# A change to a kernel

A Trainium2 kernel in Tile for eight cores. Each change is traced through the code before it is run; then its result is given, and at the end why.

## The inputs

From the reference program:

~~~python
D_MODEL = 1024
BATCH = 1
SEQ = 4096
DEPTH = 1
MIX_WIDTH = D_MODEL
GLA_HEADS = 4
GLA_WIDTH = MIX_WIDTH // 2
GLA_DV = GLA_WIDTH // GLA_HEADS
GLA_DK = GLA_DV // 2
GLA_QK = GLA_HEADS * GLA_DK
GLA_GATE_RANK = 16
GLA_GATE_NORM = 16.0
GDN_HEADS = 4
GDN_WIDTH = MIX_WIDTH - GLA_WIDTH
GDN_DK = GDN_WIDTH // GDN_HEADS
GDN_DV = GDN_DK
CONV_WIDTH = 4
CHUNK = 64
LN_EPS = 1e-5
RMS_EPS = 1e-6
ALPHA = (2.0 * DEPTH) ** 0.25
BETA_INIT = (8.0 * DEPTH) ** -0.25
IN_SIZES = (
    GLA_QK,
    GLA_QK,
    GLA_WIDTH,
    GLA_GATE_RANK,
    GLA_WIDTH,
    3 * GDN_WIDTH,
    GDN_HEADS,
    GDN_HEADS,
    GDN_WIDTH,
)
IN_COLS = sum(IN_SIZES)
kernel_name = 'hymba_gla_gdn_deepnorm_adaln'
_first_inputs = setup_float32
_narrow_inputs = setup_float32
~~~

The reference program's inputs, by name, type and shape, before any split over the cores:

~~~text
x: bfloat16 [1, 4096, 1024]
c: bfloat16 [1, 1024]
w_ada: bfloat16 [1, 1024, 3072]
b_ada: bfloat16 [1, 3072]
w_in: bfloat16 [1, 1024, 3608]
gla_w_gate_up: bfloat16 [1, 16, 256]
gla_b_gate: bfloat16 [1, 256]
gla_norm_w: bfloat16 [1, 128]
gdn_conv_w: bfloat16 [1, 4, 1536]
gdn_a_log: bfloat16 [1, 4]
gdn_dt_bias: bfloat16 [1, 4]
gdn_norm_w: bfloat16 [1, 128]
w_out: bfloat16 [1, 1024, 1024]
ln_w: bfloat16 [1, 1024]
ln_b: bfloat16 [1, 1024]
~~~

## The kernel

This version passes the check below.

~~~python
import numpy as np
import ml_dtypes
from concourse import bass, mybir
from concourse.libnrt import PhysicalAddress, get_dma_mask_from_physical, logical_to_physical_core_id
from concourse.kernels.custom_comms.mesh import tile_mesh_allgather_device, tile_mesh_alltoall_device
BF = mybir.dt.bfloat16
F32 = mybir.dt.float32
AF = mybir.ActivationFunctionType
OP = mybir.AluOpType
GROUPS = [list(range(8))]
ALPHA = 2.0 ** 0.25
MESH = ("core_a", "core_b", "hbm")
LEVELS = (2, 4, 8, 16, 32, 64)
def input_shard_spec():
    return {"w_ada": (None, None, MESH), "b_ada": (None, MESH)}
def _const_table():
    r = np.arange(128)
    p, f = r[:, None], r[None, :]
    eye = (p == f).astype(np.float32)
    cols = [
        ("I", eye),
        ("TRI", (p <= f).astype(np.float32)),
        ("SU", (p > f).astype(np.float32)),
        ("NEGL", np.where(f >= p, -30000.0, 0.0)),
        ("NEGT", np.where(p > f, -30000.0, 0.0)),
        ("ONES", np.ones((128, 128))),
        ("X1M", eye + ((p % 2 == 1) & (f == p - 1))),
        ("Z1M", eye + ((f % 2 == 1) & (p == f - 1))),
    ]
    for s in LEVELS:
        m = eye + (((p // s) % 2 == 0) & ((f // s) == (p // s) + 1))
        odd = ((r // s) % 2) == 1
        cols.append((f"LM{s}", m[:, odd]))
    cols.append(("E64", (r == 64).astype(np.float32)[:, None]))
    cols.append(("PAD", np.zeros((128, 1))))
    offs, o = {}, 0
    for n, a in cols:
        offs[n] = (o, a.shape[1])
        o += a.shape[1]
    table = np.concatenate([np.asarray(a, np.float32) for _, a in cols], axis=1)
    return table.astype(ml_dtypes.bfloat16), offs
def kernel(tc, ins, outs):
    nc = tc.nc
    out = outs[0]
    table, offs = _const_table()
    table_d = nc.inline_tensor(table, name="const_table")
    flags_np = np.ones((8, 128, 1), np.float32)
    flags_np[0] = 0.0
    flags_d = nc.inline_tensor(flags_np, name="halo_flags")
    pid_sp = nc.sync.partition_id()
    pid_gp = nc.gpsimd.partition_id()
    from contextlib import ExitStack
    es = ExitStack()
    with es:
        cpool = es.enter_context(tc.sbuf_pool(name="consts", bufs=1))
        wpool = es.enter_context(tc.sbuf_pool(name="weights", bufs=1))
        hp = es.enter_context(tc.sbuf_pool(name="half", bufs=1))
        dp = es.enter_context(tc.sbuf_pool(name="dbl", bufs=2))
        psA = es.enter_context(tc.psum_pool(name="psA", bufs=3))
        drp = es.enter_context(tc.tile_pool(name="drp", bufs=1, space=bass.MemoryType.DRAM))
        psB = es.enter_context(tc.psum_pool(name="psB", bufs=3))
        psC = es.enter_context(tc.psum_pool(name="psC", bufs=2))
        cnt = [0]
        def pa(shape=(128, 512), dt=F32):
            cnt[0] += 1
            return psA.tile(list(shape), dt, name=f"pa{cnt[0]}", tag="mm")
        def pb(shape=(128, 512), dt=F32):
            cnt[0] += 1
            return psB.tile(list(shape), dt, name=f"pb{cnt[0]}", tag="mx")
        def pc_(shape=(128, 512), dt=F32):
            cnt[0] += 1
            return psC.tile(list(shape), dt, name=f"pc{cnt[0]}", tag="mc")
        mm = nc.tensor.matmul
        act = nc.scalar.activation
        V = nc.vector
        G = nc.gpsimd
        I32 = mybir.dt.int32
        def bc(ap2, n):
            return ap2.unsqueeze(1).broadcast_to([128, n, ap2.shape[1]])
        def sb(x):
            return x.unsqueeze(2).broadcast_to([128, 4, 128])
        tiny = cpool.tile([128, 128], BF, name="tiny")
        V.memset(tiny[:], 0.0)
        ct = cpool.tile([128, table.shape[1]], BF, name="ct")
        nc.sync.dma_start(out=tiny[0:8, :], in_=ins["c"][0, :].rearrange("(k p) -> k p", p=128))
        nc.scalar.dma_start(out=ct[:, 0:128], in_=table_d[:, 0:128])
        nc.scalar.dma_start(out=tiny[8:11, :], in_=ins["b_ada"][0, :].rearrange("(t p) -> t p", p=128))
        nc.scalar.dma_start(out=tiny[12:60, :], in_=ins["gdn_conv_w"][0].rearrange("j (c p) -> j c p", p=128))
        wada = hp.tile([128, 8, 384], BF, name="wada", tag="scr")
        nc.sync.dma_start(out=wada[:, 0:4], in_=ins["w_ada"][0, 0:512].rearrange("(k p) n -> p k n", p=128))
        nc.sync.dma_start(out=wada[:, 4:8], in_=ins["w_ada"][0, 512:1024].rearrange("(k p) n -> p k n", p=128))
        nw = cpool.tile([128, 2], BF, name="nw")
        def C(n):
            o, w = offs[n]
            return ct[:, o : o + w]
        I = C("I")
        halo = hp.tile([128, 1024], BF, name="halo", tag="attT0")
        G.memset(halo[:], 0.0)
        xs = []
        def load_x(h):
            xt = cpool.tile([128, 2, 1024], BF, name=f"xt{h}")
            xs.append(xt)
            base = pid_sp * 256 + h * 2048
            nc.sync.dma_start(
                out=xt[:], in_=ins["x"][0, bass.ds(base, 256), :].rearrange("(t p) n -> p t n", p=128)
            )
        flag = cpool.tile([128, 1], F32, name="flag")
        for h in range(2):
            hb = (pid_gp * 256 + (h * 2048 + 4093)) % 4096
            G.dma_start(out=halo[4 * h + 1 : 4 * h + 4, :], in_=ins["x"][0, bass.ds(hb, 3), :])
        G.dma_start(out=flag[:], in_=flags_d[bass.ds(pid_gp, 1), :, :].rearrange("a p o -> p (a o)"))
        load_x(0)
        win = ins["w_in"][0].rearrange("(k p) n -> p k n", p=128)
        def wload(name, a, n):
            t = wpool.tile([128, 8, n], BF, name=name, tag=name)
            nc.sync.dma_start(out=t[:], in_=win[:, :, a : a + n])
            return t
        w_k = wload("w_k", 2064, 512)
        nc.sync.dma_start(out=ct[:, 128:], in_=table_d[:, 128:])
        wsm = wpool.tile([128, 8, 128], BF, name="wsm")
        V.memset(wsm[:], 0.0)
        nc.scalar.dma_start(out=wsm[:, :, 0:16], in_=win[:, :, 1024:1040])
        nc.scalar.dma_start(out=wsm[:, :, 32:40], in_=win[:, :, 3088:3096])
        gup = wpool.tile([128, 256], BF, name="gup")
        V.memset(gup[:], 0.0)
        nc.scalar.dma_start(out=gup[0:16, :], in_=ins["gla_w_gate_up"][0])
        nc.scalar.dma_start(out=gup[64:65, :], in_=ins["gla_b_gate"][0:1, :])
        hd = cpool.tile([128, 8], BF, name="hd")
        nc.scalar.dma_start(out=hd[:, 0:4], in_=ins["gdn_a_log"][0, :].partition_broadcast(128))
        nc.scalar.dma_start(out=hd[:, 4:8], in_=ins["gdn_dt_bias"][0, :].partition_broadcast(128))
        w_q = wload("w_q", 1552, 512)
        w_vv = wload("w_vv", 2576, 512)
        w_qkv = [w_q, w_k, w_vv]
        w_gqk = wload("w_gqk", 0, 512)
        w_v = wload("w_v", 512, 512)
        load_x(1)
        nc.scalar.dma_start(out=nw[:, 0:1], in_=ins["gla_norm_w"][0, :].unsqueeze(1))
        nc.scalar.dma_start(out=nw[:, 1:2], in_=ins["gdn_norm_w"][0, :].unsqueeze(1))
        w_og = wpool.tile([128, 2, 8, 512], BF, name="w_og", tag="w_og")
        nc.sync.dma_start(out=w_og[:, 0], in_=win[:, :, 1040:1552])
        nc.sync.dma_start(out=w_og[:, 1], in_=win[:, :, 3096:3608])
        wo = wpool.tile([128, 8, 1024], BF, name="wout")
        nc.sync.dma_start(out=wo[:], in_=ins["w_out"][0].rearrange("(k p) n -> p k n", p=128))
        ptn = pb((128, 128), BF)
        nc.tensor.transpose(out=ptn[:], in_=tiny[:], identity=I)
        tinyT = cpool.tile([128, 64], F32, name="tinyT")
        V.tensor_copy(out=tinyT[:], in_=ptn[:, 0:64])
        c_sb = cpool.tile([128, 8], BF, name="c_sb")
        V.tensor_copy(out=c_sb[:], in_=ptn[:, 0:8])
        convf = tinyT[:, 12:60].rearrange("p (j c) -> p j c", j=4)
        pm = pb()
        for t in range(3):
            for k in range(8):
                mm(pm[:, t : t + 1], lhsT=wada[:, k, t * 128 : (t + 1) * 128], rhs=c_sb[:, k : k + 1],
                   start=(k == 0), stop=(k == 7))
        mod_m = cpool.tile([128, 3], F32, name="mod_m")
        V.tensor_tensor(out=mod_m[:], in0=pm[:, 0:3], in1=tinyT[:, 8:11], op=OP.add)
        mod = cpool.tile([128, 8, 3], F32, name="mod")
        tile_mesh_allgather_device(tc, mod[:], mod_m[:], "R p f -> S p R f", replica_groups=GROUPS)
        dg = wpool.tile([128, 12, 4, 128], BF, name="dg", tag="dg")
        def diag(cs):
            for c in cs:
                for j in range(4):
                    V.tensor_scalar(out=dg[:, c, j, :], in0=I, scalar1=convf[:, j, c : c + 1], scalar2=None, op0=OP.mult)
        nwh = cpool.tile([128, 2], F32, name="nwh")
        V.tensor_scalar(out=nwh[:], in0=nw[:], scalar1=0.5, scalar2=None, op0=OP.mult)
        n1 = {}
        for s in LEVELS[:-1]:
            n1[s] = wpool.tile([128, 8, 128], BF, name=f"n1_{s}")
            G.tensor_copy(out=n1[s][:], in_=bc(I, 8))
        n1[64] = wpool.tile([128, 8, 64], BF, name="n1_64")
        sbd = wpool.tile([128, 2, 2, 2, 128], BF, name="sbd")
        G.memset(sbd[:], 0.0)
        qbd = wpool.tile([128, 2, 2, 256], BF, name="qbd")
        G.memset(qbd[:], 0.0)
        nexpa = cpool.tile([128, 4], F32, name="nexpa")
        act(nexpa[:], hd[:, 0:4], AF.Exp)
        V.tensor_scalar(out=nexpa[:], in0=nexpa[:], scalar1=-1.0, scalar2=None, op0=OP.mult)
        modf = mod[:].rearrange("p r t -> p (r t)")
        sc1 = cpool.tile([128, 8], F32, name="sc1")
        V.tensor_scalar(out=sc1[:], in0=modf[:, 8:16], scalar1=1.0, scalar2=None, op0=OP.add)
        shf = modf[:, 0:8]
        def scale_wout():
            gcol = cpool.tile([128, 8], BF, name="gcol")
            V.tensor_scalar(out=gcol[:], in0=modf[:, 16:24], scalar1=1.0, scalar2=1.0 / ALPHA, op0=OP.add, op1=OP.mult)
            grep_ = hp.tile([128, 1024], BF, name="grep", tag="sil0")
            for n in range(2):
                pg = pc_()
                for q in range(4):
                    mm(pg[:, q * 128 : (q + 1) * 128], lhsT=gcol[:, n * 4 + q : n * 4 + q + 1].broadcast_to([128, 128]),
                       rhs=I, start=True, stop=True)
                act(grep_[:, n * 512 : (n + 1) * 512], pg[:], AF.Copy)
                yield
            for k in range(8):
                V.tensor_tensor(out=wo[:, k, :], in0=wo[:, k, :], in1=grep_[:], op=OP.mult)
                yield
        mhalf = hp.tile([128, 1], F32, name="mhalf")
        G.memset(mhalf[:], -0.5)
        def rsqrt(dst, x, shape):
            G.tensor_tensor(out=dst, in0=x, in1=mhalf[:, 0:1].broadcast_to([128] + list(shape)) if len(shape) == 1 else mhalf[:, 0:1].unsqueeze(1).broadcast_to([128] + list(shape)), op=OP.pow)
        st = [dict(), dict()]
        hTs = [hp.tile([128, 8, 260], BF, name=f"hT{h}") for h in range(2)]
        qkvT = hp.tile([128, 12, 256], BF, name="qkvT")
        glaqk = hp.tile([128, 2, 2, 256], BF, name="glaqk")
        def h_transpose(h):
            xt, hT = xs[h], hTs[h]
            for t in range(2):
                px = pa((128, 8, 128), BF)
                for k in range(8):
                    nc.tensor.transpose(out=px[:, k, :], in_=xt[:, t, k * 128 : (k + 1) * 128], identity=I)
                for k in range(8):
                    o = hT[:, k, 4 + t * 128 : 4 + (t + 1) * 128]
                    if t == 0:
                        V.tensor_scalar(out=o, in0=px[:, k, :], scalar1=sc1[:, k : k + 1], scalar2=shf[:, k : k + 1],
                                        op0=OP.mult, op1=OP.add)
                    else:
                        act(o, px[:, k, :], AF.Identity, bias=shf[:, k : k + 1], scale=sc1[:, k : k + 1])
                yield
            if h == 0:
                ph = pa((128, 8, 8), BF)
                for k in range(8):
                    nc.tensor.transpose(out=ph[:, k, :], in_=halo[:, k * 128 : (k + 1) * 128], identity=I[:, 0:8])
                hh = cpool.tile([128, 8, 8], F32, name="hh")
                V.tensor_tensor(out=hh[:], in0=ph[:], in1=sc1[:].unsqueeze(2).broadcast_to([128, 8, 8]), op=OP.mult)
                V.tensor_tensor(out=hh[:], in0=hh[:], in1=shf.unsqueeze(2).broadcast_to([128, 8, 8]), op=OP.add)
                st[0]["h_last"] = V.tensor_scalar(out=hT[:, :, 0:4], in0=hh[:, :, 0:4], scalar1=flag[:], scalar2=None,
                                                  op0=OP.mult)
                V.tensor_copy(out=hTs[1][:, :, 0:4], in_=hh[:, :, 4:8])
                yield
        def qkv_part(h, order):
            hT = hTs[h]
            pend = []
            def conv(c, r0, r1):
                pc = pa((128, 2, 256))
                for e, r in ((0, r0), (1, r1)):
                    for j in range(4):
                        mm(pc[:, e, :], lhsT=dg[:, c + e, j, :], rhs=r[:, 1 + j : 257 + j],
                           start=(j == 0), stop=(j == 3))
                th = dp.tile([128, 2, 256], BF, name=f"th{h}_{c}", tag="th")
                act(th[:], pc[:], AF.Tanh, scale=0.5)
                V.scalar_tensor_tensor(out=qkvT[:, c : c + 2, :], in0=th[:], scalar=1.0, in1=pc[:],
                                       op0=OP.add, op1=OP.mult)
                if c < 8:
                    sq = hp.tile([128, 2, 256], BF, name=f"sq{h}_{c}", tag=f"sq{c}")
                    G.tensor_tensor(out=sq[:], in0=qkvT[:, c : c + 2, :], in1=qkvT[:, c : c + 2, :], op=OP.mult)
                    st[h][f"sq{c}"] = sq
            for c in order:
                raws = []
                for e in range(2):
                    pr = pa((128, 260))
                    w = w_qkv[c // 4]
                    cc = (c + e) % 4
                    for k in range(8):
                        mm(pr[:], lhsT=w[:, k, cc * 128 : (cc + 1) * 128], rhs=hT[:, k, 0:260], start=(k == 0), stop=(k == 7))
                    raw = dp.tile([128, 260], BF, name=f"raw{h}_{c + e}", tag=f"raw{e}")
                    act(raw[:], pr[:], AF.Copy)
                    raws.append(raw)
                    yield
                    if e == 0 and pend:
                        conv(*pend.pop())
                        yield
                pend.append((c, raws[0], raws[1]))
            conv(*pend.pop())
            yield
        def gqk(h):
            S, hT = st[h], hTs[h]
            for i, o in ((1, 256), (0, 0)):
                pt = pa((128, 2, 256))
                for g in range(2):
                    for k in range(8):
                        mm(pt[:, g, :], lhsT=w_gqk[:, k, o + g * 128 : o + (g + 1) * 128], rhs=hT[:, k, 4:260],
                           start=(k == 0), stop=(k == 7))
                    if g == 0:
                        yield
                act(glaqk[:, i], pt[:], AF.Copy)
                yield
        def vproj(h):
            S, hT = st[h], hTs[h]
            if h == 0:
                vt = hp.tile([128, 2, 512], BF, name="vt0")[:]
            else:
                dgl = wpool.tile([128, 12, 4, 128], BF, name="dgl", tag="dg")[:].rearrange("p a b c -> p (a b c)")
                S["dgl"] = dgl
                vt = dgl[:, 0:1024].rearrange("p (a b) -> p a b", a=2)
            S["vt"] = vt
            for t in range(2):
                pv = pa()
                for k in range(8):
                    mm(pv[:], lhsT=hT[:, k, 4 + t * 128 : 4 + (t + 1) * 128], rhs=w_v[:, k, :], start=(k == 0), stop=(k == 7))
                    if k == 3:
                        yield
                act(vt[:, t, :], pv[:], AF.Copy)
                yield
        def ogproj(h):
            S, hT = st[h], hTs[h]
            if h == 0:
                sil = hp.tile([128, 2, 2, 512], BF, name="sil0", tag="sil0")[:]
            else:
                sil = late["ln"][:, 0:4, :].rearrange("p (a b) n -> p a b n", a=2)
            S["sil"] = sil
            for t in range(2):
                for e in range(2):
                    w = w_og[:, e]
                    po = (pc_ if (h, t, e) == (1, 1, 1) else pa)()
                    for k in range(8):
                        mm(po[:], lhsT=hT[:, k, 4 + t * 128 : 4 + (t + 1) * 128], rhs=w[:, k, :], start=(k == 0), stop=(k == 7))
                        if k in (1, 3, 5):
                            yield
                    th = dp.tile([128, 512], BF, name=f"tg{h}_{e}_{t}", tag="th")
                    act(th[:], po[:], AF.Tanh, scale=0.5)
                    V.scalar_tensor_tensor(out=sil[:, t, e, :], in0=th[:], scalar=1.0, in1=po[:], op0=OP.add, op1=OP.mult)
                    yield
        def small_gates(h):
            S, hT = st[h], hTs[h]
            ps = pa()
            for k in range(8):
                mm(ps[:, 0:256], lhsT=wsm[:, k, :], rhs=hT[:, k, 4:260], start=(k == 0), stop=(k == 7))
            smT = hp.tile([128, 256], BF, name=f"smT{h}", tag="smT")
            act(smT[:], ps[:, 0:256], AF.Identity, bias=C("E64"))
            yield
            pab = pc_((128, 2, 8))
            for t in range(2):
                mm(pab[:, t, :], lhsT=smT[:, t * 128 : (t + 1) * 128], rhs=I[:, 32:40], start=True, stop=True)
            pz = pc_((128, 2, 256))
            for g in range(2):
                mm(pz[:, g, :], lhsT=gup[:, g * 128 : (g + 1) * 128], rhs=smT[:], start=True, stop=True)
            scr = hp.tile([128, 6160], BF, name=f"scr{h}", tag="scr")
            pos = [0]
            def carve(shape, dt):
                n = int(np.prod(shape)) * (2 if dt == F32 else 1)
                ap = scr[:, pos[0] : pos[0] + n]
                pos[0] += n
                assert pos[0] <= 6160
                if dt == F32:
                    ap = ap.bitcast(F32)
                if len(shape) > 1:
                    names = "abcd"[: len(shape)]
                    ap = ap.rearrange("p (" + " ".join(names) + ") -> p " + " ".join(names),
                                      **{k: v for k, v in zip(names, shape)})
                return ap
            az = carve([520], F32)
            b16 = carve([512], F32)
            bl = carve([4, 128], F32)
            e1 = carve([2, 256], BF)
            e2 = carve([2, 256], BF)
            e3 = carve([2, 256], BF)
            e4 = carve([2, 256], BF)
            GT = carve([2, 4, 128], BF)
            S["GT"] = GT
            S["az"] = scr[:, 0:512].rearrange("p (a b c) -> p a b c", a=2, b=2)
            xa = dp.tile([128, 2, 4], F32, name=f"xa{h}", tag="xa")
            V.tensor_tensor(out=xa[:], in0=pab[:, :, 0:4], in1=bc(hd[:, 4:8], 2), op=OP.add)
            tb = dp.tile([128, 2, 4], F32, name=f"tb{h}", tag="tb")
            act(tb[:], pab[:, :, 4:8], AF.Tanh, scale=0.5)
            act(az[:, 0:512], pz[:].rearrange("p g t -> p (g t)"), AF.Abs)
            act(az[:, 512:520], xa[:].rearrange("p t h -> p (t h)"), AF.Abs)
            act(az, az, AF.Exp, scale=-1.0)
            act(az, az, AF.Ln, bias=1.0)
            yield
            sp = dp.tile([128, 8], F32, name=f"sp{h}", tag="sp")
            V.scalar_tensor_tensor(out=sp[:], in0=xa[:].rearrange("p t h -> p (t h)"), scalar=0.0, in1=az[:, 512:520],
                                   op0=OP.max, op1=OP.add)
            gb = dp.tile([128, 2, 4], BF, name=f"gb{h}", tag="gb")
            V.tensor_tensor(out=gb[:], in0=sp[:].rearrange("p (t h) -> p t h", t=2), in1=bc(nexpa[:], 2), op=OP.mult)
            gf = gb[:].rearrange("p t h -> p (t h)")
            gf32 = dp.tile([128, 8], F32, name=f"gf32{h}", tag="gf32")
            V.tensor_copy(out=gf32[:], in_=gf)
            for p in range(8):
                V.tensor_scalar(out=GT[:, p // 4, p % 4, :], in0=C("TRI"), scalar1=gf32[:, p : p + 1], scalar2=None, op0=OP.mult)
            be = dp.tile([128, 2, 4], F32, name=f"be{h}", tag="be")
            V.tensor_scalar(out=be[:], in0=tb[:], scalar1=0.5, scalar2=0.5, op0=OP.mult, op1=OP.add)
            S["be"] = be
            ls = az[:, 0:512]
            V.scalar_tensor_tensor(out=ls, in0=pz[:].rearrange("p g t -> p (g t)"), scalar=0.0, in1=az[:, 0:512],
                                   op0=OP.min, op1=OP.subtract)
            for q in range(4):
                qs = slice(q * 128, (q + 1) * 128)
                V.tensor_tensor_scan(out=b16[:, qs], data0=C("ONES"), data1=ls[:, qs], initial=0.0, op0=OP.mult, op1=OP.add)
            yield
            pd = pc_((128, 3, 8))
            for i, m in enumerate(("TRI", "ONES", "SU")):
                mm(pd[:, i, :], lhsT=C(m), rhs=gf, start=True, stop=True)
            ed = dp.tile([128, 3, 2, 4], F32, name=f"ed{h}", tag="ed")
            act(ed[:].rearrange("p a t h -> p a (t h)"), pd[:], AF.Exp)
            S["ed"] = ed
            S["L"], S["LT"], S["E"] = [], [], []
            for t in range(2):
                pD = pc_((128, 4, 128))
                mm(pD[:], lhsT=I, rhs=bc(C("NEGL"), 4), start=True, stop=False)
                for hh in range(4):
                    mm(pD[:, hh, :], lhsT=GT[:, t, hh, :], rhs=C("SU"), start=False, stop=(hh == 3))
                L = hp.tile([128, 4, 128], BF, name=f"L{h}{t}", tag=f"L{t}")
                act(L[:], pD[:], AF.Exp)
                S["L"].append(L)
                yield
            for t in range(2):
                pT = pc_((128, 4, 128))
                mm(pT[:], lhsT=I, rhs=bc(C("NEGT"), 4), start=True, stop=False)
                mm(pT[:], lhsT=C("SU"), rhs=GT[:, t], start=False, stop=True)
                LT = hp.tile([128, 4, 128], BF, name=f"LT{h}{t}", tag=f"LT{t}")
                act(LT[:], pT[:], AF.Exp)
                S["LT"].append(LT)
                pE = pc_((128, 4, 128))
                mm(pE[:], lhsT=C("ONES"), rhs=GT[:, t], start=True, stop=True)
                Et = hp.tile([128, 4, 128], BF, name=f"E{h}{t}", tag=f"E{t}")
                act(Et[:], pE[:], AF.Exp)
                S["E"].append(Et)
                yield
            b4 = b16.rearrange("p (c t) -> p c t", t=128)
            br = ls.rearrange("p (c t) -> p c t", t=128)
            V.tensor_tensor(out=br, in0=b4, in1=b4[:, :, 63:64].broadcast_to([128, 4, 128]), op=OP.subtract)
            G.tensor_tensor(out=bl, in0=b4[:, :, 127:128].broadcast_to([128, 4, 128]), in1=b4, op=OP.subtract)
            def fl(t):
                return t.rearrange("p g t -> p (g t)")
            act(fl(e2), ls, AF.Exp, scale=-1.0 / 16)
            act(fl(e1), ls, AF.Exp, scale=1.0 / 16)
            act(fl(e4), bl.rearrange("p c t -> p (c t)"), AF.Exp, scale=1.0 / 16)
            act(fl(e3), b16, AF.Exp, scale=1.0 / 16)
            dec = hp.tile([128, 2, 2], F32, name=f"dec{h}", tag=f"dec{h}")
            act(dec[:], b4[:, :, 127].rearrange("p (g t) -> p t g", g=2), AF.Exp, scale=1.0 / 16)
            S["dec"], S["e"] = dec, (e1, e2, e3, e4)
            yield
        def gla_local(h):
            S = st[h]
            e1, e2, e3, e4 = S["e"]
            V.tensor_tensor(out=e2, in0=glaqk[:, 1], in1=e2, op=OP.mult)
            for g2 in range(2):
                sl = slice(64 * g2, 64 * g2 + 64)
                V.tensor_tensor(out=qbd[sl, :, g2, :], in0=glaqk[sl, 0], in1=e1[sl], op=OP.mult)
            G.tensor_tensor(out=e4, in0=glaqk[:, 1], in1=e4, op=OP.mult)
            if h == 0:
                attT = hp.tile([128, 1024], BF, name="attT0", tag="attT0")[:].rearrange("p (a b c) -> p a b c", a=2, b=4)
                qb = hp.tile([128, 2, 256], BF, name="qb0")[:]
                upd = hp.tile([128, 2, 2, 128], BF, name="upd0")[:]
            else:
                sl1 = S["slot1"]
                attT = sl1[:, 2048:3072].rearrange("p (a b c) -> p a b c", a=2, b=4)
                qb = sl1[:, 3072:3584].rearrange("p (a b) -> p a b", a=2)
                upd = sl1[:, 3584:4096].rearrange("p (a b c) -> p a b c", a=2, b=2)
            G.tensor_tensor(out=qb, in0=glaqk[:, 0], in1=e3, op=OP.mult)
            kp, kd, vt = e2, e4, S["vt"]
            S["attT"], S["qb"], S["upd"] = attT, qb, upd
            yield
            pts = []
            for t in range(2):
                ts = slice(t * 128, (t + 1) * 128)
                pt = pc_((128, 4, 128))
                for g in range(2):
                    mm(pt[:, 2 * g : 2 * g + 2, :], lhsT=kp[:, g, ts], rhs=qbd[:, g, :, ts], start=True, stop=True)
                V.tensor_tensor(out=attT[:, t], in0=pt[:], in1=bc(C("TRI"), 4), op=OP.mult)
            yield
            pkt = pc_((128, 2, 2, 128), BF)
            for t in range(2):
                for g in range(2):
                    nc.tensor.transpose(out=pkt[:, t, g, :], in_=kd[:, g, t * 128 : (t + 1) * 128], identity=I)
            kdT = S["az"]
            act(kdT, pkt[:], AF.Copy)
            yield
            for t in range(2):
                pu = pc_((128, 2, 256))
                for g in range(2):
                    mm(pu[:, g, :], lhsT=kdT[:, t, g, :], rhs=vt[:, t, g * 256 : (g + 1) * 256], start=True, stop=True)
                act(upd[0:64, t], pu[0:64, :, 0:128], AF.Copy)
                act(upd[64:128, t], pu[64:128, :, 128:256], AF.Copy)
            yield
            dec = S["dec"]
            EX = hp.tile([128, 8, 228], BF, name=f"EX{h}", tag="EX")
            S["EX"] = EX
            dd = dp.tile([128, 2], F32, name=f"dd{h}", tag="dd")
            V.tensor_tensor(out=dd[:], in0=dec[:, 0, :], in1=dec[:, 1, :], op=OP.mult)
            V.memset(EX[:, :, 225:228], 0.0)
            for g in range(2):
                V.scalar_tensor_tensor(out=EX[:, 4 * g : 4 * g + 4, 192:224],
                                       in0=upd[:, 0, g, :].rearrange("p (a b) -> p a b", a=4),
                                       scalar=dec[:, 1, g : g + 1],
                                       in1=upd[:, 1, g, :].rearrange("p (a b) -> p a b", a=4), op0=OP.mult, op1=OP.add)
                V.tensor_copy(out=EX[:, 4 * g : 4 * g + 4, 224:225],
                              in_=dd[:, g : g + 1].unsqueeze(1).broadcast_to([128, 4, 1]))
            yield
        GX = hp.tile([128, 2, 8, 128], BF, name="GX")
        Z = hp.tile([128, 8, 128], BF, name="Z")[:]
        mix0 = hp.tile([128, 8192], BF, name="mix0", tag="mix0")
        RHS = mix0[:, 0:2048].rearrange("p (a b c) -> p a b c", a=2, b=4)
        qE = hp.tile([128, 2, 4, 128], BF, name="qE")
        GA, X = GX[:, 0], GX[:, 1]
        def split(tl, s, par):
            return tl.rearrange("p q (b e s) -> p q b e s", e=2, s=s)[:, :, :, par, :]
        def slots(h):
            S = st[h]
            S["slot0"] = wpool.tile([128, 8, 512], BF, name="slot0", tag="w_q")[:].rearrange("p a b -> p (a b)")
            S["slot1"] = wpool.tile([128, 8, 512], BF, name="slot1", tag="w_k")[:].rearrange("p a b -> p (a b)")
        def gdn_local(h):
            S = st[h]
            ed, be = S["ed"], S["be"]
            if h == 0:
                KQ = mix0[:, 2048:4096].rearrange("p (a b c) -> p a b c", a=2, b=4)
                UW = mix0[:, 4096:6144].rearrange("p (a b c) -> p a b c", a=2, b=4)
                MTQ = mix0[:, 6144:8192].rearrange("p (a b c) -> p a b c", a=2, b=4)
            else:
                sl0, sl1 = S["slot0"], S["slot1"]
                KQ = sl0[:, 0:2048].rearrange("p (a b c) -> p a b c", a=2, b=4)
                UW = sl0[:, 2048:4096].rearrange("p (a b c) -> p a b c", a=2, b=4)
                MTQ = sl1[:, 0:2048].rearrange("p (a b c) -> p a b c", a=2, b=4)
            if h == 0:
                BM = hp.tile([128, 4, 256], BF, name="BM0")[:]
            else:
                BM = S["dgl"][:, 1024:2048].rearrange("p (a b) -> p a b", a=4)
            B0, M0 = BM[:, :, 0:128], BM[:, :, 128:256]
            MT, QpT = MTQ[:, :, :, 0:128], MTQ[:, :, :, 128:256]
            S["KQ"], S["UW"], S["MT"], S["QpT"], S["B0"] = KQ, UW, MT, QpT, B0
            pss = pb((128, 2, 8))
            for c in (4, 6):
                for e in range(2):
                    for t in range(2):
                        mm(pss[:, t, c + e : c + e + 1], lhsT=S[f"sq{c}"][:, e, t * 128 : (t + 1) * 128],
                           rhs=C("ONES")[:, 0:1], start=True, stop=True)
            ssk = dp.tile([128, 2, 4], F32, name=f"ssk{h}", tag="ssk")
            V.tensor_scalar(out=ssk[:], in0=pss[:, :, 4:8], scalar1=4e-6, scalar2=None, op0=OP.add)
            rk2 = dp.tile([128, 2, 4], F32, name=f"rk2{h}", tag="rk2")
            V.reciprocal(out=rk2[:], in_=ssk[:])
            brk2 = dp.tile([128, 2, 4], F32, name=f"brk2{h}", tag="brk2")
            V.tensor_tensor(out=brk2[:], in0=be[:], in1=rk2[:], op=OP.mult)
            nb = dp.tile([128, 2, 4], F32, name=f"nb{h}", tag="nb")
            V.tensor_scalar(out=nb[:], in0=brk2[:], scalar1=-1.0, scalar2=None, op0=OP.mult)
            for t in range(2):
                ts = slice(t * 128, (t + 1) * 128)
                pA = pb((128, 4, 128))
                for hh in range(4):
                    mm(pA[:, hh, :], lhsT=qkvT[:, 4 + hh, ts], rhs=qkvT[:, 4 + hh, ts], start=True, stop=True)
                L = S["L"][t]
                for hh in range(4):
                    V.scalar_tensor_tensor(out=L[:, hh, :], in0=pA[:, hh, :], scalar=nb[:, t, hh : hh + 1], in1=L[:, hh, :],
                                           op0=OP.mult, op1=OP.mult)
                V.tensor_tensor(out=GA[:, 4 * t : 4 * t + 4, :], in0=L[:], in1=bc(I, 4), op=OP.add)
                G.tensor_tensor(out=X[:, 4 * t : 4 * t + 4, :], in0=GA[:, 4 * t : 4 * t + 4, :], in1=bc(C("X1M"), 4), op=OP.mult)
                yield
            c2 = dp.tile([128, 2, 4], F32, name=f"c2{h}", tag="c2")
            V.tensor_tensor(out=c2[:], in0=nb[:], in1=ed[:, 0], op=OP.mult)
            for p in range(8):
                G.tensor_scalar(out=S["L"][p // 4][:, p % 4, :], in0=I, scalar1=ed[:, 1, p // 4, p % 4 : p % 4 + 1],
                                scalar2=None, op0=OP.mult)
            for t in range(2):
                pz1 = pb((128, 4, 128), BF)
                for p in range(4):
                    nc.tensor.transpose(out=pz1[:, p, :], in_=GA[:, 4 * t + p, :], identity=I)
                V.tensor_tensor(out=Z[:, 4 * t : 4 * t + 4, :], in0=pz1[:], in1=bc(C("Z1M"), 4), op=OP.mult)
                yield
            def side():
                for t in range(2):
                    ts = slice(t * 128, (t + 1) * 128)
                    pk = pb((128, 4, 128), BF)
                    for c in range(4):
                        nc.tensor.transpose(out=pk[:, c, :], in_=qkvT[:, 4 + c, ts], identity=I)
                    V.tensor_tensor(out=RHS[:, t, :, 128:256], in0=pk[:], in1=sb(c2[:, t, :]), op=OP.mult)
                    for hh in range(4):
                        act(KQ[:, t, hh, 0:128], pk[:, hh, :], AF.Copy, scale=ed[:, 2, t, hh : hh + 1])
                    yield
                for t in range(2):
                    ts = slice(t * 128, (t + 1) * 128)
                    pQ = pb((128, 4, 128))
                    for hh in range(4):
                        mm(pQ[:, hh, :], lhsT=qkvT[:, 4 + hh, ts], rhs=qkvT[:, hh, ts], start=True, stop=True)
                    V.tensor_tensor(out=KQ[:, t, :, 128:256], in0=pQ[:], in1=S["LT"][t][:], op=OP.mult)
                    G.tensor_tensor(out=qE[:, t], in0=qkvT[:, 0:4, ts], in1=S["E"][t][:], op=OP.mult)
                    yield
                pss = pb((128, 2, 4))
                for c in (0, 2):
                    for e in range(2):
                        for t in range(2):
                            mm(pss[:, t, c + e : c + e + 1], lhsT=S[f"sq{c}"][:, e, t * 128 : (t + 1) * 128],
                               rhs=C("ONES")[:, 0:1], start=True, stop=True)
                epsq = hp.tile([128, 2, 4], F32, name=f"epsq{h}")
                V.tensor_scalar(out=epsq[:], in0=pss[:], scalar1=4e-6, scalar2=1e-6 * 128, op0=OP.add, op1=OP.mult)
                S["epsq"] = epsq
                rk = dp.tile([128, 2, 4], F32, name=f"rk{h}", tag="rk")
                rsqrt(rk[:], ssk[:], (2, 4))
                c1 = dp.tile([128, 2, 4], F32, name=f"c1{h}", tag="c1")
                V.scalar_tensor_tensor(out=c1[:], in0=be[:], scalar=0.5, in1=rk[:], op0=OP.mult, op1=OP.mult)
                yield
                for t in range(2):
                    ts = slice(t * 128, (t + 1) * 128)
                    pv = pb((128, 4, 128), BF)
                    for c in range(4):
                        nc.tensor.transpose(out=pv[:, c, :], in_=qkvT[:, 8 + c, ts], identity=I)
                    V.tensor_tensor(out=RHS[:, t, :, 0:128], in0=pv[:], in1=sb(c1[:, t, :]), op=OP.mult)
                    yield
            sd = side()
            for s in LEVELS:
                nb_ = 64 // s
                last = s == LEVELS[-1]
                lm = C(f"LM{s}").rearrange("p (b s) -> p b s", s=s).unsqueeze(1).broadcast_to([128, 4, nb_, s])
                def odd(q0, q1):
                    return n1[s][:, q0:q1, :].unsqueeze(2) if last else split(n1[s][:], s, 1)[:, q0:q1]
                for t in range(2):
                    p1 = pb((128, 4, 64))
                    for p in range(4):
                        mm(p1[:, p, :], lhsT=GA[:, 4 * t + p, :], rhs=split(Z, s, 1)[:, 4 * t + p], start=True, stop=True)
                    V.tensor_tensor(out=odd(4 * t, 4 * t + 4), in0=p1[:].rearrange("p q (b s) -> p q b s", s=s), in1=lm, op=OP.mult)
                yield
                next(sd, None)
                for t in range(2):
                    p3 = pb((128, 4, 64))
                    for p in range(4):
                        q = 4 * t + p
                        mm(p3[:, p, :], lhsT=X[:, q, :], rhs=odd(q, q + 1)[:, 0], start=True, stop=True)
                    act(split(Z, s, 1)[:, 4 * t : 4 * t + 4], p3[:].rearrange("p q (b s) -> p q b s", s=s), AF.Copy)
                    if not last:
                        p2 = pb((128, 4, 64))
                        for p in range(4):
                            q = 4 * t + p
                            mm(p2[:, p, :], lhsT=n1[s][:, q, :], rhs=split(X, s, 0)[:, q], start=True, stop=True)
                        act(split(X, s, 0)[:, 4 * t : 4 * t + 4], p2[:].rearrange("p q (b s) -> p q b s", s=s), AF.Copy)
                yield
                next(sd, None)
            for _ in sd:
                pass
            for t in range(2):
                for q in range(2):
                    pu = pb((128, 2, 256))
                    for e in range(2):
                        hh = 2 * q + e
                        mm(pu[:, e, :], lhsT=Z[:, 4 * t + hh, :], rhs=RHS[:, t, hh, :], start=True, stop=True)
                    act(UW[:, t, 2 * q : 2 * q + 2, :], pu[:], AF.Copy)
                yield
            def evac(q, o, i):
                if q == 0:
                    act(o, i, AF.Copy)
                else:
                    V.tensor_copy(out=o, in_=i)
            for q in range(2):
                pbm = pb((128, 2, 256))
                for e in range(2):
                    hh = 2 * q + e
                    mm(pbm[:, e, :], lhsT=KQ[:, 0, hh, 0:128], rhs=UW[:, 0, hh, :], start=True, stop=False)
                    mm(pbm[:, e, 128:256], lhsT=I, rhs=S["L"][0][:, hh, :], start=False, stop=True)
                evac(q, BM[:, 2 * q : 2 * q + 2, :], pbm[:])
            yield
            for t in (1, 0):
                for q in range(2):
                    pmq = pb((128, 2, 256))
                    for e in range(2):
                        hh = 2 * q + e
                        mm(pmq[:, e, :], lhsT=UW[:, t, hh, 128:256], rhs=KQ[:, t, hh, :], start=True, stop=False)
                        mm(pmq[:, e, 0:128], lhsT=I, rhs=S["L"][t][:, hh, :], start=False, stop=False)
                        mm(pmq[:, e, 128:256], lhsT=I, rhs=qE[:, t, hh, :], start=False, stop=True)
                    evac(q, MTQ[:, t, 2 * q : 2 * q + 2, :], pmq[:])
                yield
            EX = S["EX"]
            for q in range(2):
                pc = pb((128, 2, 256))
                for e in range(2):
                    hh = 2 * q + e
                    mm(pc[:, e, 0:128], lhsT=MT[:, 1, hh, :], rhs=B0[:, hh, :], start=True, stop=False)
                    mm(pc[:, e, 0:128], lhsT=KQ[:, 1, hh, 0:128], rhs=UW[:, 1, hh, 0:128], start=False, stop=True)
                    S["g_last"] = mm(pc[:, e, 128:256], lhsT=M0[:, hh, :], rhs=MT[:, 1, hh, :], start=True, stop=True)
                ex = EX[:, 4 * q : 4 * q + 4, :].rearrange("p (e j) f -> p e j f", e=2)
                for e in range(2):
                    S["ex_act"] = act(ex[:, e, :, 0:128], bc(pc[:, e, 128:256], 2), AF.Copy)
                S["ex_dve"] = V.tensor_copy(out=ex[:, :, :, 128:192], in_=pc[:, :, 0:128].rearrange("p e (j c) -> p e j c", j=2))
            yield
        def exchange(h):
            S = st[h]
            EV = hp.tile([128, 8, 228], BF, name=f"EV{h}", tag="EV")
            S["EV"] = EV
            tile_mesh_alltoall_device(tc, EV[:], S["EX"][:], "R p S f -> S p R f", replica_groups=GROUPS)
        ST = [hp.tile([128, 9, 96], BF, name=f"ST{h}") for h in range(2)]
        V.memset(ST[0][:, 0, :], 0.0)
        def chain(h):
            S = st[h]
            EV, T = S["EV"], ST[h]
            if h == 1:
                V.tensor_copy(out=T[:, 0, :], in_=ST[0][:, 8, :])
            dcol = hp.tile([128, 8], F32, name=f"dc{h}", tag="dcol")
            V.tensor_copy(out=dcol[:], in_=EV[:, :, 224])
            for c in range(8):
                if c == 7:
                    back(h)
                    if h == 1:
                        break
                pS = pb((128, 64))
                mm(pS[:], lhsT=EV[:, c, 0:128], rhs=T[:, c, 0:64], start=True, stop=True)
                S["ch_last"] = V.tensor_tensor(out=T[:, c + 1, 0:64], in0=pS[:], in1=EV[:, c, 128:192], op=OP.add)
                V.scalar_tensor_tensor(out=T[:, c + 1, 64:96], in0=T[:, c, 64:96], scalar=dcol[:, c : c + 1],
                                       in1=EV[:, c, 192:224], op0=OP.mult, op1=OP.add)
                yield
        def back(h):
            S = st[h]
            BK = hp.tile([128, 8, 96], BF, name=f"BK{h}", tag="BK")
            S["BK"] = BK
            tile_mesh_alltoall_device(tc, BK[:], ST[h][:, 0:8, :], "R p S f -> S p R f", replica_groups=GROUPS)
        def states(h):
            S = st[h]
            BK = S["BK"]
            S["S0"] = [BK[:, 2 * hh : 2 * hh + 2, 0:64] for hh in range(4)]
            S1 = hp.tile([128, 2, 256], BF, name=f"S1{h}", tag="sq4")[:].rearrange("p a b -> p (a b)").rearrange("p (a b) -> p a b", a=4)
            S["S1"] = [S1[:, hh, :] for hh in range(4)]
            p1 = pb((128, 4, 128))
            for hh in range(4):
                mm(p1[:, hh, :], lhsT=S["MT"][:, 0, hh, :], rhs=S["S0"][hh], start=True, stop=True)
            V.tensor_tensor(out=S1, in0=p1[:], in1=S["B0"], op=OP.add)
            for g2 in range(2):
                sl = slice(64 * g2, 64 * g2 + 64)
                bk = BK[sl, :, 64:96].rearrange("p (g i) f -> p g i f", g=2)
                act(sbd[sl, 0, :, g2, :].rearrange("p g (i f) -> p g i f", i=4), bk, AF.Copy)
                for g in range(2):
                    V.scalar_tensor_tensor(out=sbd[sl, 1, g, g2, :].rearrange("p (i f) -> p i f", i=4), in0=bk[:, g],
                                           scalar=S["dec"][sl, 0, g : g + 1],
                                           in1=S["upd"][sl, 0, g, :].rearrange("p (i f) -> p i f", i=4),
                                           op0=OP.mult, op1=OP.add)
        def osc_tile(h, t):
            if (h, t) == (1, 0):
                return st[1]["dgl"][:, 2048:6144]
            tag = "w_vv" if (h, t) == (0, 1) else "w_gqk"
            return wpool.tile([128, 8, 512], BF, name=f"osc{h}{t}", tag=tag)[:].rearrange("p a b -> p (a b)")
        def out_tile(h, t):
            S = st[h]
            osc = osc_tile(h, t)
            px, pz_ = ((pc_, pa), (pb, pb), (pc_, pc_), (pa, pa))[2 * h + t]
            ss = dp.tile([128, 8], F32, name=f"ss{h}{t}", tag="ss")
            rs = dp.tile([128, 8], F32, name=f"rs{h}{t}", tag="rs")
            junk = dp.tile([128, 128], BF, name=f"jk{h}{t}", tag="junk")
            y = osc[:, 0:1024].rearrange("p (a b) -> p a b", a=8)
            pd = px((128, 4, 128))
            for hh in range(4):
                mm(pd[:, hh, :], lhsT=S["KQ"][:, t, hh, 128:256], rhs=S["UW"][:, t, hh, 0:128], start=True, stop=False)
                mm(pd[:, hh, :], lhsT=S["QpT"][:, t, hh, :], rhs=S[f"S{t}"][hh], start=False, stop=True)
            pg = px((128, 4, 128))
            for g in range(2):
                mm(pg[:, 2 * g : 2 * g + 2, :], lhsT=S["qb"][:, g, t * 128 : (t + 1) * 128], rhs=sbd[:, t, g, :, :],
                   start=True, stop=False)
                for e in range(2):
                    hh = 2 * g + e
                    mm(pg[:, hh, :], lhsT=S["attT"][:, t, hh, :], rhs=S["vt"][:, t, hh * 128 : (hh + 1) * 128],
                       start=False, stop=(e == 1))
            for src, o in ((pd, 4), (pg, 0)):
                for hh in range(4):
                    act(junk[:], src[:, hh, :], AF.Square, scale=(2.0 / 256) ** 0.5, accum_out=ss[:, o + hh : o + hh + 1])
                r4 = rs[:, o : o + 4]
                if o:
                    G.tensor_tensor(out=r4, in0=ss[:, 4:8], in1=S["epsq"][:, t, :], op=OP.add)
                else:
                    G.tensor_scalar(out=r4, in0=ss[:, 0:4], scalar1=64e-6, scalar2=None, op0=OP.add)
                rsqrt(r4, r4, (4,))
            yield
            for src, o in ((pd, 4), (pg, 0)):
                for hh in range(4):
                    V.scalar_tensor_tensor(out=y[:, o + hh, :], in0=src[:, hh, :], scalar=rs[:, o + hh : o + hh + 1],
                                           in1=S["sil"][:, t, o // 4, hh * 128 : (hh + 1) * 128],
                                           op0=OP.mult, op1=OP.mult)
                    if hh % 2:
                        yield
            py = pb((128, 8, 128), BF)
            for i in (4, 5, 6, 7, 0, 1, 2, 3):
                nc.tensor.transpose(out=py[:, i, :], in_=y[:, i, :], identity=I)
            yT = osc[:, 1024:2048].rearrange("p (a b) -> p a b", a=8)
            for i in (1, 0):
                act(yT[:, 4 * i : 4 * i + 4, :], py[:, 4 * i : 4 * i + 4, :], AF.Copy, scale=nwh[:, i : i + 1])
            yield
            st6 = dp.tile([128, 2, 6], F32, name=f"st6{h}{t}", tag="st6")
            pzs = []
            for n in range(2):
                pz = pz_()
                pzs.append(pz)
                mm(pz[:], lhsT=I, rhs=xs[h][:, t, n * 512 : (n + 1) * 512], start=True, stop=False)
                for i, k in enumerate((4, 5, 6, 7, 0, 1, 2, 3)):
                    mm(pz[:], lhsT=yT[:, k, :], rhs=wo[:, k, n * 512 : (n + 1) * 512], start=False, stop=(i == 7))
                    if i in (1, 3, 5):
                        yield
                if n == 0:
                    V.bn_stats(out=st6[:, n, :], in_=pz[:])
                yield
            V.bn_stats(out=st6[:, 1, :], in_=pzs[1][:])
            mv = dp.tile([128, 2], F32, name=f"mv{h}{t}", tag="mv")
            V.bn_aggr(out=mv[:], in_=st6[:].rearrange("p a b -> p (a b)"))
            rstd = dp.tile([128, 1], F32, name=f"rstd{h}{t}", tag="rstd")
            V.tensor_scalar(out=rstd[:], in0=mv[:, 1:2], scalar1=1e-5 / (ALPHA * ALPHA), scalar2=None, op0=OP.add)
            rsqrt(rstd[:], rstd[:], (1,))
            zn = osc[:, 2048:3072]
            ob = osc[:, 3072:4096]
            if h == 0:
                nmu = dp.tile([128, 1], F32, name=f"nmu{h}{t}", tag="nmu")
                V.scalar_tensor_tensor(out=nmu[:], in0=mv[:, 0:1], scalar=-1.0, in1=rstd[:], op0=OP.mult, op1=OP.mult)
                yield
                for n in range(2):
                    act(zn[:, n * 512 : (n + 1) * 512], pzs[n][:], AF.Identity, bias=nmu[:], scale=rstd[:])
                V.tensor_tensor(out=ob, in0=zn, in1=late["w"], op=OP.mult)
                V.tensor_tensor(out=ob, in0=ob, in1=late["b"], op=OP.add)
            else:
                yield
                for n in range(2):
                    cs = slice(n * 512, (n + 1) * 512)
                    V.scalar_tensor_tensor(out=zn[:, cs], in0=pzs[n][:], scalar=mv[:, 0:1], in1=late["w"][:, cs],
                                           op0=OP.subtract, op1=OP.mult)
                V.scalar_tensor_tensor(out=ob, in0=zn, scalar=rstd[:], in1=late["b"], op0=OP.mult, op1=OP.add)
            send_out(h, t, ob)
            yield
        POOL, SP = mybir.EngineType.Pool, mybir.EngineType.SP
        PARTS = ((1, 2), (2, 3), (3, 4), (4, 5), (5, 6), (6, 7), (7, 8))
        gather = [None, None]
        def open_gather(h):
            if h == 0:
                r0 = hp.tile([128, 8192], BF, name="recv00", tag="mix0")[:]
                parts0 = [r0[:, lo * 1024 : hi * 1024].rearrange("p (s n) -> s p n", s=hi - lo) for lo, hi in PARTS]
                r1 = drp.tile([8, 128, 1024], BF, name="recv01")[:]
                parts1 = [r1[lo:hi] for lo, hi in PARTS]
                shared = [r0, r1]
            else:
                ra = wpool.tile([128, 8, 512], BF, name="recv10a", tag="w_q")[:].rearrange("p a b -> p (a b)")
                rb = wpool.tile([128, 8, 512], BF, name="recv10b", tag="w_k")[:].rearrange("p a b -> p (a b)")
                r1 = wpool.tile([128, 8192], BF, name="recv11", tag="w_og")[:]
                parts0 = [x[:, (lo % 4) * 1024 : ((hi - 1) % 4 + 1) * 1024].rearrange("p (s n) -> s p n", s=hi - lo)
                          for x, (lo, hi) in zip((ra, ra, ra, rb, rb, rb, rb), PARTS)]
                parts1 = [r1[:, lo * 1024 : hi * 1024].rearrange("p (s n) -> s p n", s=hi - lo) for lo, hi in PARTS]
                shared = [ra, rb, r1]
            ctx = tc.collective(replica_groups=GROUPS, shared_outs=shared, sems=2 * len(PARTS), stream=f"out{h}")
            gather[h] = (ctx, ctx.__enter__(), (parts0, parts1))
        def close_gather(h):
            gather[h][0].__exit__(None, None, None)
        def send_out(h, t, ob):
            rows = out[0, h * 2048 : (h + 1) * 2048, :].rearrange("(s t p) n -> t s p n", s=8, t=2, p=128)[t]
            cc, parts = gather[h][1], gather[h][2][t]
            sems = cc.sems[t * len(PARTS) : (t + 1) * len(PARTS)]
            for arm in tc.SwitchCoreId([POOL, SP], n=128):
                rank = arm.logical % 8
                phys = [logical_to_physical_core_id(arm.logical - rank + r) for r in range(8)]
                if rank == 0:
                    nc.sync.dma_start(out=rows[0], in_=ob)
                    cc.wait_entry_barrier(synchronizes=parts)
                    for sem, (lo, hi), part in zip(sems, PARTS, parts):
                        inc = sum(bin(get_dma_mask_from_physical(phys[r], phys[0])).count("1") for r in range(lo, hi))
                        cc.wait_inc(sem, inc, acquire=[part])
                        nc.sync.dma_start(out=rows[lo:hi].rearrange("s p n -> p s n"), in_=part.rearrange("s p n -> p s n"))
                else:
                    pa_ = PhysicalAddress.from_phys(phys[0])
                    sem, part, lo = next((x, y, lo) for x, y, (lo, hi) in zip(sems, parts, PARTS) if lo <= rank < hi)
                    cc.remote_dma(part[rank - lo], ob, remote_sem=sem, pid=pa_.pnc, routing_id=pa_.rid,
                                  dma_engine_mask=get_dma_mask_from_physical(phys[rank], phys[0]))
        late = {}
        def late_loads():
            tl = wpool.tile([128, 8, 512], BF, name="late", tag="w_v")
            late["ln"] = tl
            late["w"] = tl[:, 4:6, :].rearrange("p a b -> p (a b)")
            late["b"] = tl[:, 6:8, :].rearrange("p a b -> p (a b)")
            nc.sync.dma_start(out=late["w"], in_=ins["ln_w"][0, :].partition_broadcast(128))
            nc.sync.dma_start(out=late["b"], in_=ins["ln_b"][0, :].partition_broadcast(128))
            yield
        def run(level, gen):
            with tc.high_priority(offset=tc.cur_priority - level * 4000):
                for _ in gen:
                    pass
        def chainit(*gens):
            for g in gens:
                yield from g
        def alternate(*gens):
            live = list(gens)
            while live:
                for g in list(live):
                    if next(g, "end") == "end":
                        live.remove(g)
                    else:
                        yield
        def once(fn, *args):
            fn(*args)
            yield
        run(1, once(diag, (4, 5, 6, 7)))
        run(1, h_transpose(0))
        run(2, small_gates(0))
        run(5, scale_wout())
        run(2, qkv_part(0, (4, 6)))
        with tc.issue_after(st[0]["h_last"].ins):
            run(3, once(diag, (0, 1, 2, 3)))
            run(4, once(diag, (8, 9, 10, 11)))
        run(4, qkv_part(0, (0, 2, 8, 10)))
        run(6, h_transpose(1))
        run(5, gqk(0))
        run(5, vproj(0))
        run(5, gla_local(0))
        run(3, gdn_local(0))
        run(3, once(exchange, 0))
        run(6, small_gates(1))
        run(6, qkv_part(1, (4, 6)))
        run(7, qkv_part(1, (0, 2)))
        run(3, chain(0))
        run(7, gqk(1))
        run(7, qkv_part(1, (8, 10)))
        run(8, vproj(1))
        slots(1)
        run(4, gla_local(1))
        run(3, gdn_local(1))
        run(3, once(exchange, 1))
        run(10, late_loads())
        og0, og1 = ogproj(0), ogproj(1)
        tl = [out_tile(h, t) for h in range(2) for t in range(2)]
        def pull(gen, n):
            for _ in range(n):
                if next(gen, "end") == "end":
                    break
        E = mybir.EngineType
        def steps(seq):
            for step in seq.split():
                if step == "ST":
                    states(1)
                elif step[0] == "E":
                    open_gather(int(step[1]))
                elif step[0] == "X":
                    close_gather(int(step[1]))
                elif step[0] == "o":
                    pull(og1, int(step[1:]))
                else:
                    pull(tl[int(step[1])], int(step[2:] or 1))
        with tc.manual_schedule(engines={E.PE}):
            pull(og0, 4)
            with tc.issue_after(st[1]["g_last"].ins):
                states(0)
                pull(og0, 6)
            for _ in chain(1):
                pull(og0, 1)
        with tc.manual_schedule(engines={E.PE, E.DVE, E.Activation, E.Pool}):
            steps("F0 E0")
            with tc.issue_after(st[1]["ch_last"].ins):
                steps("Y0")
            steps("Y0 Y0 Y0 o4 F1 o2 T0 o4 ST Y1 Y1 Y1 Y1 A0 A0 A0 A0 F2 B0 B0 T1 B0 B0 S0 Y2 Y2 Z0 Y2 Y2 A1 A1 A1 A1 "
                  "F3 B1 B1 B1 B1 S1 o2 Z1 X0 E1 T2 o4 Y3 Y3 Y3 Y3 A2 A2 A2 A2 B2 B2 T3 B2 B2 S2 Z2 A3 A3 A3 A3 B3 B3 B3 B3 S3 Z3 X1")
~~~

## The check

Each version is built for the chip and then run in the instruction-level simulator with its race detector on. The run must end, and the outputs must be finite and agree with the reference within bounds. A version can fail by a data race, a semaphore race, a deadlock, NaN or inf, wrong values, a read of memory that it has not written, or a refusal by the build. The simulator fills memory that was never written with NaN and refuses most reads of bytes that still belong to an earlier tile. Tile gives a tile its slot at its first write; tiles of one tag take their slots in the order in which the code first writes them, while other ready work may be reordered; a deadlock over slots is found when the kernel is built.

## Change 1, to the kernel above

~~~diff
--- before.py
+++ after.py
@@ -919,5 +919,5 @@
             steps("F0 E0")
             with tc.issue_after(st[1]["ch_last"].ins):
                 steps("Y0")
-            steps("Y0 Y0 Y0 o4 F1 o2 T0 o4 ST Y1 Y1 Y1 Y1 A0 A0 A0 A0 F2 B0 B0 T1 B0 B0 S0 Y2 Y2 Z0 Y2 Y2 A1 A1 A1 A1 "
-                  "F3 B1 B1 B1 B1 S1 o2 Z1 X0 E1 T2 o4 Y3 Y3 Y3 Y3 A2 A2 A2 A2 B2 B2 T3 B2 B2 S2 Z2 A3 A3 A3 A3 B3 B3 B3 B3 S3 Z3 X1")
+            steps("Y0 Y0 Y0 o4 F1 T0 o2 ST Y1 Y1 Y1 Y1 A0 A0 A0 A0 F2 B0 B0 T1 B0 B0 o2 S0 Y2 Y2 Z0 Y2 Y2 A1 A1 A1 A1 "
+                  "B1 B1 B1 B1 F3 S1 T2 o4 Z1 X0 E1 o4 Y3 Y3 Y3 Y3 A2 A2 A2 A2 B2 B2 T3 B2 B2 S2 Z2 A3 A3 A3 A3 B3 B3 B3 B3 S3 Z3 X1")
~~~

### Trace

1. The diff changes only the step string given to `steps`.
   - (a) `F1 o2 T0 o4 ST` becomes `F1 T0 o2 ST`. This touches psA, psB and the `og1` progress.
   - (b) An `o2` is added before `S0`, where the second pair of `B0` ends. This touches psA and `sil` of half 1.
   - (c) `F3 B1 B1 B1 B1 S1 o2 Z1 X0 E1 T2 o4` becomes `B1 B1 B1 B1 F3 S1 T2 o4 Z1 X0 E1 o4`. This touches psA, psB, psC, `osc` of tile 2 and the collective's tags.

2. Generator counts. `out_tile` yields 1 (F) + 4 (Y) + 1 (T) + 8 (A and B) + 1 (S) + 1 (Z) = 16. All these letters simply pull once from `tl[int(step[1])]`, so only order per tile matters. In the new string each of tiles 0 to 3 has F, four Y, T, four A, four B, S, Z in that sequence. For tile 2, `T2` still follows the fourth `Y2` and precedes `A2`. `T3` follows `Y3`. No stage is shifted.

3. Is `sil` of half 1 written before its use? `ogproj` yields at k = 1, 3, 5 and after the write: 4 per (t,e), 16 in all. Before: 4+2+4+2+4 = 16. After: 4+2+2+4+4 = 16. The first `Y2` reads `S["sil"][:, t, o // 4, ...]` with t=0, e=1. By then pulls 1–8 have run, and pull 8 executes the `scalar_tensor_tensor` for (0,1) before its yield. `Y3` needs t=1; 16 pulls precede it. Closed, with no slack for `Y2`: the write is in program order ahead of the read and Tile orders the pair.

4. psA, 3 banks, in the fixed PE order. `o4` takes and frees one for og (0,0). `o2` opens og (0,1): 1. `A0` opens the first pz: 2. `B0` opens the second: 3. The added `o2` finishes og (0,1) and its readers `act(th...)` and the vector write: 2. `Z0` reads both `pzs`: 0. `F3` takes pd and pg: 2. `o4` after `T2` opens and closes og (1,0): peak 3. `Y3` frees pd and pg; `A3`/`B3` take 2. No first write waits on a reader that comes later.

5. psB, 3 banks. `F1` takes 2. `T0` takes the third for `py`, which the two `act(yT...)` in the same pull free. `ST` takes the third for `p1`, freed by the add in the same call. `Y1` returns 2. `T1` takes and frees one. `A1` and `B1` hold 2 until `Z1`. The moved `T2` now falls while both are held: does `py` find a bank? 2 + 1 = 3, and its reads sit in that same pull. It fits exactly. `T3` comes after `Z1`.

6. psC, 2 banks. `F2` takes 2 (tile 2 uses `pc_`), freed by the fourth `Y2`. The final `o4` is og (1,1), sent to `pc_` by `(h, t, e) == (1, 1, 1)`. It completes before `A2` opens one and `B2` the second. Peak 2, closed.

7. Does ST overwrite something tile 1 still needs? `states(1)` rewrites `sbd` and takes tag `sq4` from half 0's S1. Readers are `F0` and `F1` (`rhs=sbd[:, t, g, :, :]`, `S[f"S{t}"]`), both ahead of ST still. The moved `T0` touches `y`, `py` and `yT`, not `sbd` or S1.

8. Tags reused at `E1`: `w_q` and `w_k` hold KQ, UW, MTQ, attT, qb, upd of half 1, read last by `F3`, which precedes `E1`. `w_og` is still read by og (1,1) after `E1`; was that boundary moved? Before, 12 pulls preceded `E1`; after, 4+2+2+4 = 12. The last four fall after it in both, so the position of the opening relative to weight reads is unchanged. How the collective takes its slots is not in the printed code, but this order does not alter it.

9. SBUF double buffers. `rs` of tile 3 opens at `F3`, after tile 1's and tile 2's rs were last read in Y. `st6` holds at most one tile at a time. `th` of each og block is consumed in its own pull. `osc11` (tag `w_gqk`) is first written in `Y3`, after `Z0`, as its predecessor `osc00` requires. `T2` writes `dgl` columns 3072–4095, clear of `vt` at 0–1023.

10. Bank collisions: og (0,1) stays open beside pz groups, yet each is its own tile, hence its own bank, so no `first_mm` clears another's bits; the Trainium skill puts the zero region at one 2 KiB bank. On Pool, `F3`'s rsqrt still precedes `S1`'s, and the sends keep the order `Z0`, `Z1`, `X0`, `E1`.

11. Weighing: no fault emerged. The riskiest new access is `T2`'s `py` as third psB tile while tile 1's two pz are live; it closes because `act(yT[:, 4 * i : 4 * i + 4, :], py[...]` runs in the same pull. The reordering is forecast to pass.

Verdict before the run: it passes the check (chance of passing: 94 in 100).

### Result

The version passed the check.

## Why change 1 passed

A near version read memory that it had not written, or went out of bounds:

~~~text
concourse.bass_interp.WorkerFailure: Worker process crashed during simulation: 1 (exit code 1), 2 (exit code 1), 3 (exit code 1), 4 (exit code 1), 5 (exit code 1), 6 (exit code 1), 7 (exit code 1), 8 (exit code 1)
Worker 1 raised RuntimeError: Attempt to read data for sbuf tensor late_2076 (id: 162) accessed memory that's potentially conflicting with
- w_v_160 (line 115, id: 20)
(The other workers' errors are in this exception's `raised`, and on stderr.)
~~~

From that version to this one:

~~~diff
--- before.py
+++ after.py
@@ -920,4 +920,4 @@
             with tc.issue_after(st[1]["ch_last"].ins):
                 steps("Y0")
-            steps("Y0 Y0 Y0 o4 F1 T0 o2 ST Y1 Y1 Y1 Y1 A0 A0 A0 A0 F2 B0 B0 T1 B0 B0 S0 Y2 Y2 Z0 Y2 Y2 A1 A1 A1 A1 "
-                  "B1 B1 B1 B1 o2 F3 S1 T2 o4 Z1 X0 E1 o4 Y3 Y3 Y3 Y3 A2 A2 A2 A2 B2 B2 T3 B2 B2 S2 Z2 A3 A3 A3 A3 B3 B3 B3 B3 S3 Z3 X1")
+            steps("Y0 Y0 Y0 o4 F1 T0 o2 ST Y1 Y1 Y1 Y1 A0 A0 A0 A0 F2 B0 B0 T1 B0 B0 o2 S0 Y2 Y2 Z0 Y2 Y2 A1 A1 A1 A1 "
+                  "B1 B1 B1 B1 F3 S1 T2 o4 Z1 X0 E1 o4 Y3 Y3 Y3 Y3 A2 A2 A2 A2 B2 B2 T3 B2 B2 S2 Z2 A3 A3 A3 A3 B3 B3 B3 B3 S3 Z3 X1")
~~~

The weak place is when half 1's `sil` is filled. `ogproj(1)` yields three times during a block's matmuls and once after its write, so block (t,e) = (0,1) is written in the eighth pull of `og1`. The first `Y2` reads exactly that block: `for src, o in ((pd, 4), (pg, 0))` starts at o = 4, so `S["sil"][:, t, o // 4, ...]` has e = 1.

The new string gives o4, o2 and the `o2` before `S0`: eight pulls, then `Y2`. The write comes first in the code, so Tile has a read-after-write to order.

The near version puts that `o2` after the four `B1`, behind every `Y2`. Six pulls leave the block unwritten when `Y2` reads it. `sil` there is `late["ln"][:, 0:4, :]`, in tag `w_v`, and block (0,1) is row 1, which the `ln_w` and `ln_b` loads (rows 4 to 7) do not fill. Those bytes still belong to the old `w_v`, as the message says: `late_2076` conflicts with `w_v_160`. The message does not print the reading instruction, but in the near version's code every other read of `late` comes after the write of its bytes, which leaves the `scalar_tensor_tensor` of `Y2`.

The deciding order is in the code, and the rule applied to it is Tile's: a read is ordered only behind writes issued earlier. The refusal of another tile's bytes is the check's.

On a chip. No chip run of this version is shown, and a pass in the simulator leaves that open.

The trace in hindsight. The forecast was right. Step 3 decided it: it counted eight pulls before the first `Y2` and saw that there was no slack; the near version, with six pulls there, fails on that read.

Two small items are false. Step 2 says that the new string has every stage of tiles 0 to 3; tile 0's `F0` and first `Y0` stand in the two `steps` calls before it, so its order still holds. Step 8 says "upd of half 1, read last by `F3`". `F3` does not read `upd`; its last read is in `states(1)`, at `ST`, still ahead of `E1`, so the conclusion stands. The other counts recompute: 16 yields per tile, 16 `og1` pulls, 12 before `E1`, psA and psB peaks of 3, psC of 2.

Step 8 left the collective's slot taking to unprinted code; the pass settles that, since a deadlock over slots is found when the kernel is built.

To carry over. When steps of interleaved generators are reordered, count the producer's pulls up to the one that holds its write, and check that this pull precedes the consumer's first read, taking the consumer's own inner order (here e = 1 first).
